# Earlier conditioning path in the first phase, and part of the RWKV operand preparation moved from VectorE to GpSimd

A Trainium2 kernel in raw Bass, reviewed for correctness before it was run.

## The reference

~~~python
import jax, jax.numpy as jnp
from jax import lax
import numpy as np
D_MODEL = 1024
BATCH = 1
SEQ = 128
DEPTH = 1
DEC_BATCH = 1
DEC_SEQ = 512
PAST_LEN = 128
GRID_W = 64
HEAD_DIM = 64
N_Q_HEADS = 8
N_KV_HEADS = 2
GQA_GROUP = N_Q_HEADS // N_KV_HEADS
D_ATTN = N_Q_HEADS * HEAD_DIM
D_KV = N_KV_HEADS * HEAD_DIM
RWKV_HEAD = 64
N_RWKV_HEADS = 8
D_RWKV = N_RWKV_HEADS * RWKV_HEAD
DECAY_LORA = 32
AAA_LORA = 32
GATE_LORA = 96
D_RWKV_IN = 3 * D_RWKV + 2 * DECAY_LORA + 2 * AAA_LORA + GATE_LORA
D_IN = D_ATTN + 2 * D_KV + D_RWKV_IN
D_MIX = D_ATTN + D_RWKV
RWKV_SPLITS = [D_RWKV, 2 * D_RWKV, 3 * D_RWKV, 3 * D_RWKV + 2 * DECAY_LORA, 3 * D_RWKV + 2 * DECAY_LORA + 2 * AAA_LORA]
N_GROUPS = 4
EXPERTS_PER_GROUP = 4
N_EXPERTS = N_GROUPS * EXPERTS_PER_GROUP
TOP_K_FINE = 2
D_EXPERT = 512
Q_BLOCK = 128
ROPE_THETA = 10000.0
NORM_EPS = 1e-6
GN_EPS = 64e-5
DECAY_SCALE = 0.6065306597
kernel_name = 'hymba_gqa_rwkv7_hmoe_diffusion_step'
def rms_norm(x, g):
    xf = x.astype(jnp.float32)
    y = xf * lax.rsqrt(jnp.mean(xf * xf, axis=-1, keepdims=True) + NORM_EPS)
    return (y * g.astype(jnp.float32)).astype(x.dtype)
def modulate(x, g, shift, scale):
    return rms_norm(x, g) * (1 + scale[:, None, :]) + shift[:, None, :]
def rope_2d(x, row, col):
    half = HEAD_DIM // 2
    inv = ROPE_THETA ** (-jnp.arange(0, half, 2, dtype=jnp.float32) / half)
    def rot(xa, pos):
        ang = pos.astype(jnp.float32)[:, None] * inv[None, :]
        cos, sin = jnp.cos(ang), jnp.sin(ang)
        x1, x2 = jnp.split(xa.astype(jnp.float32), 2, axis=-1)
        return jnp.concatenate([x1 * cos - x2 * sin, x1 * sin + x2 * cos], axis=-1)
    return jnp.concatenate([rot(x[..., :half], row), rot(x[..., half:], col)], axis=-1).astype(x.dtype)
def block_attention(q, k, v):
    B, Hk, G, Tq, hd = q.shape
    nb = Tq // Q_BLOCK
    qb = jnp.moveaxis(q.reshape(B, Hk, G, nb, Q_BLOCK, hd), 3, 0)
    scale = HEAD_DIM ** -0.5
    def one(qblk):
        s = jnp.einsum('bkgqd,bksd->bkgqs', qblk, k).astype(jnp.float32) * scale
        p = jax.nn.softmax(s, axis=-1).astype(v.dtype)
        return jnp.einsum('bkgqs,bksd->bkgqd', p, v)
    ob = lax.map(one, qb)
    return jnp.moveaxis(ob, 0, 3).reshape(B, Hk, G, Tq, hd)
def centred_shift(p, mu):
    zero = jnp.zeros_like(p[:, :1])
    prev = jnp.concatenate([zero, p[:, :-1]], axis=1)
    nxt = jnp.concatenate([p[:, 1:], zero], axis=1)
    return p + mu[0] * (prev - p) + mu[1] * (nxt - p)
def rwkv7_scan(r, w, k, v, kk, b, s0, reverse):
    def step(S, inp):
        r_t, w_t, k_t, v_t, kk_t, b_t = inp
        sa = jnp.einsum('bhvk,bhk->bhv', S, kk_t)
        S = S * w_t[:, :, None, :] - sa[..., None] * b_t[:, :, None, :] + v_t[..., None] * k_t[:, :, None, :]
        return S, jnp.einsum('bhvk,bhk->bhv', S, r_t)
    xs = tuple(jnp.moveaxis(a, 1, 0) for a in (r, w, k, v, kk, b))
    S, y = lax.scan(step, s0, xs, reverse=reverse)
    return jnp.moveaxis(y, 0, 1), S
def rwkv7_group(rw, lp, ctx_state):
    B, T, _ = rw.shape
    f32 = jnp.float32
    hd = lambda t: t.reshape(B, T, N_RWKV_HEADS, RWKV_HEAD)
    rw = centred_shift(rw, lp['mu_shift'])
    r, k, v, wd, ad, gd = jnp.split(rw, RWKV_SPLITS, axis=-1)
    decay_logit = lp['w0'] + jnp.einsum('btzl,zlc->btzc', jnp.tanh(wd.reshape(B, T, 2, DECAY_LORA)), lp['w_lora_up'])
    decay = jnp.exp(-DECAY_SCALE * jax.nn.sigmoid(decay_logit.astype(f32)))
    a = jax.nn.sigmoid((lp['a0'] + jnp.einsum('btzl,zlc->btzc', ad.reshape(B, T, 2, AAA_LORA), lp['a_lora_up'])).astype(f32))
    g = jnp.einsum('btl,lc->btc', jax.nn.sigmoid(gd), lp['g_lora_up']).astype(f32)
    r, k, v = r.astype(f32), k.astype(f32), v.astype(f32)
    kk = hd(k * lp['k_k'].astype(f32))
    kk = (kk * lax.rsqrt(jnp.sum(kk * kk, axis=-1, keepdims=True) + 1e-12)).reshape(B, T, D_RWKV)
    k_dir = k[:, :, None, :] * (1.0 + (a - 1.0) * lp['k_a'].astype(f32))
    b_dir = kk[:, :, None, :] * a
    if ctx_state is None:
        s0 = jnp.zeros((B, 2, N_RWKV_HEADS, RWKV_HEAD, RWKV_HEAD), f32)
    else:
        s0 = ctx_state.astype(f32)
    y_f, s_f = rwkv7_scan(hd(r), hd(decay[:, :, 0]), hd(k_dir[:, :, 0]), hd(v), hd(kk), hd(b_dir[:, :, 0]), s0[:, 0], False)
    y_b, s_b = rwkv7_scan(hd(r), hd(decay[:, :, 1]), hd(k_dir[:, :, 1]), hd(v), hd(kk), hd(b_dir[:, :, 1]), s0[:, 1], True)
    y = y_f + y_b
    mean = jnp.mean(y, axis=-1, keepdims=True)
    var = jnp.mean(jnp.square(y - mean), axis=-1, keepdims=True)
    y = ((y - mean) * lax.rsqrt(var + GN_EPS)).reshape(B, T, D_RWKV) * lp['ln_x_g'].astype(f32) + lp['ln_x_b'].astype(f32)
    bonus = jnp.sum(hd(r * k) * lp['r_k'].astype(f32), axis=-1, keepdims=True) * hd(v)
    y = (y + bonus.reshape(B, T, D_RWKV)) * g
    return y.astype(rw.dtype), jnp.stack([s_f, s_b], axis=1)
def token_mixer(h, lp, row, col, ctx_k, ctx_v, ctx_state):
    B, T, _ = h.shape
    proj = jnp.einsum('btd,de->bte', h, lp['w_in'])
    q, k, v, rw = jnp.split(proj, [D_ATTN, D_ATTN + D_KV, D_ATTN + 2 * D_KV], axis=-1)
    q = rms_norm(q.reshape(B, T, N_Q_HEADS, HEAD_DIM), lp['q_norm_g']).transpose(0, 2, 1, 3)
    k = rms_norm(k.reshape(B, T, N_KV_HEADS, HEAD_DIM), lp['k_norm_g'])
    v = v.reshape(B, T, N_KV_HEADS, HEAD_DIM)
    if ctx_k is None:
        keys, vals = k.transpose(0, 2, 1, 3), v.transpose(0, 2, 1, 3)
    else:
        q = rope_2d(q, row, col)
        keys = jnp.concatenate([rope_2d(k.transpose(0, 2, 1, 3), row, col), ctx_k.astype(k.dtype).transpose(0, 2, 1, 3)], axis=2)
        vals = jnp.concatenate([v.transpose(0, 2, 1, 3), ctx_v.astype(v.dtype).transpose(0, 2, 1, 3)], axis=2)
    o = block_attention(q.reshape(B, N_KV_HEADS, GQA_GROUP, T, HEAD_DIM), keys, vals)
    attn_out = o.reshape(B, N_Q_HEADS, T, HEAD_DIM).transpose(0, 2, 1, 3).reshape(B, T, D_ATTN)
    rwkv_out, state = rwkv7_group(rw, lp, ctx_state)
    out = jnp.einsum('btc,cd->btd', jnp.concatenate([attn_out, rwkv_out], axis=-1), lp['w_out'])
    return out, (k, v, state)
def hier_moe(h, lp):
    B, T, D = h.shape
    f32 = jnp.float32
    x = h.reshape(B * T, D)
    lc = jnp.einsum('nd,dg->ng', x, lp['router_c']).astype(f32) + lp['router_c_b'].astype(f32)
    pc = jax.nn.softmax(lc, axis=-1)
    g_idx = jnp.argmax(lc, axis=-1)
    g_hot = jax.nn.one_hot(g_idx, N_GROUPS, dtype=f32)
    g_w = jnp.sum(pc * g_hot, axis=-1, keepdims=True)
    lf = (jnp.einsum('nd,de->ne', x, lp['router_f']).astype(f32) + lp['router_f_b'].astype(f32)).reshape(-1, N_GROUPS, EXPERTS_PER_GROUP)
    lf_sel = jnp.einsum('nge,ng->ne', lf, g_hot)
    top_w, top_i = lax.top_k(jax.nn.softmax(lf_sel, axis=-1), TOP_K_FINE)
    top_w = top_w / jnp.sum(top_w, axis=-1, keepdims=True)
    expert_id = g_idx[:, None] * EXPERTS_PER_GROUP + top_i
    combine = jnp.sum(jax.nn.one_hot(expert_id, N_EXPERTS, dtype=f32) * (g_w * top_w)[..., None], axis=1)
    out = jnp.zeros_like(x)
    for e in range(N_EXPERTS):
        hid = jax.nn.silu(x @ lp['exp_gate'][e]) * (x @ lp['exp_up'][e])
        out = out + combine[:, e:e + 1].astype(x.dtype) * (hid @ lp['exp_down'][e])
    return out.reshape(B, T, D)
def trunk_layer(x, cond, lp, row, col, ctx_k, ctx_v, ctx_state):
    mod = jnp.einsum('bd,de->be', jax.nn.silu(cond), lp['w_mod']) + lp['b_mod']
    sh1, sc1, g1, sh2, sc2, g2 = jnp.split(mod, 6, axis=-1)
    mix, ctx_out = token_mixer(modulate(x, lp['norm1_g'], sh1, sc1), lp, row, col, ctx_k, ctx_v, ctx_state)
    x = x + g1[:, None, :] * mix
    x = x + g2[:, None, :] * hier_moe(modulate(x, lp['norm2_g'], sh2, sc2), lp)
    return x, ctx_out
def setup_inputs(seed: int = 0) -> dict:
    key = jax.random.key(seed)
    ks = iter(jax.random.split(key, 48))
    f32 = jnp.float32
    nrm = lambda shape, s: jax.random.normal(next(ks), shape, f32) * s
    D, L = D_MODEL, DEPTH
    return {
        'x_prompt': nrm((BATCH, SEQ, D), 1.0),
        'x_sample': nrm((DEC_BATCH, DEC_SEQ, D), 1.0),
        'cache_k': nrm((DEC_BATCH, L, PAST_LEN, N_KV_HEADS, HEAD_DIM), 1.0),
        'cache_v': nrm((DEC_BATCH, L, PAST_LEN, N_KV_HEADS, HEAD_DIM), 1.0),
        'state_rwkv': nrm((DEC_BATCH, L, 2, N_RWKV_HEADS, RWKV_HEAD, RWKV_HEAD), 0.3),
        'c': nrm((DEC_BATCH, D), 1.0),
        'c_ctx': nrm((D,), 1.0),
        'w_mod': nrm((L, D, 6 * D), D ** -0.5),
        'b_mod': nrm((L, 6 * D), 0.02),
        'norm1_g': 1.0 + nrm((L, D), 0.02),
        'norm2_g': 1.0 + nrm((L, D), 0.02),
        'w_in': nrm((L, D, D_IN), D ** -0.5),
        'mu_shift': jax.random.uniform(next(ks), (L, 2, D_RWKV_IN), f32, 0.0, 0.5),
        'q_norm_g': 1.0 + nrm((L, HEAD_DIM), 0.02),
        'k_norm_g': 1.0 + nrm((L, HEAD_DIM), 0.02),
        'w0': nrm((L, 2, D_RWKV), 0.5),
        'w_lora_up': nrm((L, 2, DECAY_LORA, D_RWKV), DECAY_LORA ** -0.5),
        'a0': nrm((L, 2, D_RWKV), 0.5),
        'a_lora_up': nrm((L, 2, AAA_LORA, D_RWKV), AAA_LORA ** -0.5),
        'g_lora_up': nrm((L, GATE_LORA, D_RWKV), GATE_LORA ** -0.5),
        'k_k': 0.85 + nrm((L, D_RWKV), 0.02),
        'k_a': 1.0 + nrm((L, D_RWKV), 0.02),
        'r_k': nrm((L, N_RWKV_HEADS, RWKV_HEAD), 0.1),
        'ln_x_g': 1.0 + nrm((L, D_RWKV), 0.02),
        'ln_x_b': nrm((L, D_RWKV), 0.02),
        'w_out': nrm((L, D_MIX, D), D_MIX ** -0.5),
        'router_c': nrm((L, D, N_GROUPS), D ** -0.5),
        'router_c_b': nrm((L, N_GROUPS), 0.01),
        'router_f': nrm((L, D, N_EXPERTS), D ** -0.5),
        'router_f_b': nrm((L, N_EXPERTS), 0.01),
        'exp_gate': nrm((L, N_EXPERTS, D, D_EXPERT), D ** -0.5),
        'exp_up': nrm((L, N_EXPERTS, D, D_EXPERT), D ** -0.5),
        'exp_down': nrm((L, N_EXPERTS, D_EXPERT, D), D_EXPERT ** -0.5),
    }
def reference(x_prompt, x_sample, cache_k, cache_v, state_rwkv, c, c_ctx, w_mod, b_mod, norm1_g, norm2_g, w_in, mu_shift, q_norm_g, k_norm_g, w0, w_lora_up, a0, a_lora_up, g_lora_up, k_k, k_a, r_k, ln_x_g, ln_x_b, w_out, router_c, router_c_b, router_f, router_f_b, exp_gate, exp_up, exp_down):
    rows = x_sample.shape[1] // GRID_W
    row = jnp.repeat(jnp.arange(rows, dtype=jnp.int32), GRID_W)
    col = jnp.tile(jnp.arange(GRID_W, dtype=jnp.int32), rows)
    cond_ctx = c_ctx[None, :]
    y_prompt, y_sample = x_prompt, x_sample
    ks, vs, ss = [], [], []
    for l in range(DEPTH):
        lp = dict(w_mod=w_mod[l], b_mod=b_mod[l], norm1_g=norm1_g[l], norm2_g=norm2_g[l], w_in=w_in[l],
                  mu_shift=mu_shift[l], q_norm_g=q_norm_g[l], k_norm_g=k_norm_g[l], w0=w0[l], w_lora_up=w_lora_up[l],
                  a0=a0[l], a_lora_up=a_lora_up[l], g_lora_up=g_lora_up[l], k_k=k_k[l], k_a=k_a[l], r_k=r_k[l],
                  ln_x_g=ln_x_g[l], ln_x_b=ln_x_b[l], w_out=w_out[l], router_c=router_c[l], router_c_b=router_c_b[l],
                  router_f=router_f[l], router_f_b=router_f_b[l], exp_gate=exp_gate[l], exp_up=exp_up[l], exp_down=exp_down[l])
        y_prompt, (k_l, v_l, s_l) = trunk_layer(y_prompt, cond_ctx, lp, None, None, None, None, None)
        ks.append(k_l)
        vs.append(v_l)
        ss.append(s_l)
        y_sample, _ = trunk_layer(y_sample, c, lp, row, col, cache_k[:, l], cache_v[:, l], state_rwkv[:, l])
    new_cache_k = jnp.stack(ks, axis=1)
    new_cache_v = jnp.stack(vs, axis=1)
    new_state_rwkv = jnp.stack(ss, axis=1)
    return (y_prompt, y_sample, new_cache_k, new_cache_v, new_state_rwkv)
_drawn_inputs = setup_inputs
def setup_inputs(seed=0):
    import zlib
    import numpy as np
    out = dict(_drawn_inputs(seed))
    spreads = {}
    factors = {'state_rwkv': 4.462,
     'q_norm_g': 8.0,
     'k_norm_g': 8.276,
     'k_k': 3.271,
     'ln_x_g': 34.895,
     'ln_x_b': 37.06,
     'router_c_b': 28.974,
     'router_f_b': 78.778,
     'cache_k': 8.0,
     'cache_v': 8.0,
     'norm2_g': 4.031}
    for name, (base, spread) in spreads.items():
        noise = np.random.default_rng([zlib.crc32(name.encode()), seed]).standard_normal(out[name].shape)
        drawn = base * np.exp(spread * noise) if base else spread * noise
        out[name] = __import__('jax').numpy.asarray(drawn.astype(out[name].dtype))
    for name, factor in factors.items():
        out[name] = (out[name] * factor).astype(out[name].dtype)
    return out
~~~

## The kernel before

This version passed the check below.

Parts that the change does not touch are left out, as marked.

~~~python
from contextlib import ExitStack
import numpy as np
import concourse.bass as bass
from concourse import mybir
F32 = mybir.dt.float32
I32 = mybir.dt.int32
ACT = mybir.ActivationFunctionType
ALU = mybir.AluOpType
AX = mybir.AxisListType
P = 128
D = 1024
KT = D // P
T_CTX, T_LAT = 128, 512
T = T_CTX + T_LAT
NTT = T // P
HD = 64
NQ, NKV = 8, 2
D_ATTN = NQ * HD
D_KV = NKV * HD
D_QKV = D_ATTN + 2 * D_KV
PAST = 128
D_RWKV = 512
NC4 = D_RWKV // P
LORA_IN = 128
GATE_LORA = 96
NET = 14
C = 64
NCH = T // C
DS = 0.6065306597
LEVELS = 6
NG, EPG, NE = 4, 4, 16
FE = 512
NT = 25
MIN_TILES = T * 2 // P
EPS = 1e-6
GN_EPS = 64e-5
GRID_W = 64
BIG = 3.0e38
_CONST = {}
# ... lines 40 to 48 left out
NCONST = _const_cols()
def const_table():
# ... lines 51 to 92 left out
    return out
class Chain:
    def __init__(self, eng, sem):
        self.eng, self.sem, self.n = eng, sem, 0
    def __call__(self, ins):
        self.n += 1
        ins.then_inc(self.sem, 1)
        self.eng.wait_ge(self.sem, self.n)
def build(nc, x_prompt, x_sample, cache_k, cache_v, state_rwkv, c, c_ctx, w_mod, b_mod, norm1_g, norm2_g, w_in,
          mu_shift, q_norm_g, k_norm_g, w0, w_lora_up, a0, a_lora_up, g_lora_up, k_k, k_a, r_k, ln_x_g, ln_x_b,
# ... lines 103 to 105 left out
    with ctx:
        phase_sems = []
        def sem(name):
            one = nc.alloc_semaphore(name)
# ... lines 110 to 112 left out
        arena = ctx.enter_context(nc.sbuf_tensor("arena", [P, 53000], F32))
        ps = ctx.enter_context(nc.psum_tensor("ps", [P, 8, 512], F32))
# ... lines 115 to 142 left out
        w0v, a0v = take(2, NC4), take(2, NC4)
        kkv, kav, ka1v, rkv, lngv, lnbv = (take(NC4) for _ in range(6))
        gq, gk = take(HD), take(HD)
        lorabd = take(4, D_RWKV)
# ... lines 147 to 152 left out
        slot_f = take(2, NTT)
        cond2 = take(KT, 2)
        slot_i = ctx.enter_context(nc.sbuf_tensor("slot_i", [P, 2 * NTT], I32))
        eid_i = ctx.enter_context(nc.sbuf_tensor("eid_i", [P, NT + 1], I32))
        CB = top[0]
        rws = view(CB, NET, T)
        qkv = view(CB + NET * T, NTT, D_QKV)
        R = CB + NET * T + NTT * D_QKV
        attn_d = nc.dram_tensor("attn_scratch", (P, NC4 * T), F32, kind="Internal").ap()
        bonus_d = nc.dram_tensor("bonus_scratch", (P, NC4 * T), F32, kind="Internal").ap()
        xg_d = nc.dram_tensor("gathered_tokens", ((NT + 1) * P, D), F32, kind="Internal").ap()
        yg_d = nc.dram_tensor("expert_outputs", (NT * P, D), F32, kind="Internal").ap()
        at = R
        xs = view(at, NTT, D); at += NTT * D
        shift1 = view(at, 2, D); gain1 = view(at + 2 * D, 2, D); at += 4 * D
        ring = view(at, 3, KT, 512); at += 3 * KT * 512
        hT = view(at, KT, T); at += KT * T
        htmp = view(at, 2, D); at += 2 * D
        raw = view(at, 2, T + 4); at += 2 * (T + 4)
        cond = view(at, 2, KT, 2); at += 4 * KT
        modrow = view(at, 2, 512); at += 1024
        junk = htmp
        kcache, vcache = view(at, P), view(at + P, P); at += 2 * P
        chunk_src = [(w_mod[0][:, 512 * j:512 * (j + 1)], 512) for j in range(4)]
        for lo, hi in ((0, 512), (512, 768), (768, 1280), (1280, 1792), (1792, 2304), (2304, 2528)):
            chunk_src.append((w_in[0][:, lo:hi], hi - lo))
        ld_const, ld_x, ld_small, ld_ring0, ld_ring1, ld_ring2 = (
            sem(n) for n in ("ld_const", "ld_x", "ld_small", "ld_ring0", "ld_ring1", "ld_ring2"))
        ld_ring = [ld_ring0, ld_ring1, ld_ring2]
        ring_used, lora_zero, cond_ready, cond_sig = sem("ring_used"), sem("lora_zero"), sem("cond_ready"), sem("cond_sig")
        mu_ready = sem("mu_ready")
        modrow_mm, modrow_ok, bc_mm, bc_ok = sem("modrow_mm"), sem("modrow_ok"), sem("bc_mm"), sem("bc_ok")
        ld_bg = sem("ld_bg")
        ssq_ok, var_ok, std_ok, h_ok, hT_mm, hT_ok = (sem(n) for n in ("ssq_ok", "var_ok", "std_ok", "h_ok", "hT_mm", "hT_ok"))
        qkv_mm, q_ok, kv_ok, rw_mm, raw_ok, shift_ok = (sem(n) for n in ("qkv_mm", "q_ok", "kv_ok", "rw_mm", "raw_ok", "shift_ok"))
        st_cv, raw_zero = sem("st_cv"), sem("raw_zero")
        dve1, act1, pool1 = sem("dve1"), sem("act1"), sem("pool1")
        bmod2 = view(CB + NET * T, 4, 512)
        g1row = view(CB + NET * T + 2048, D)
        assert at <= 53000, at
        def col(v):
            return v.rearrange("(t p) -> p t", p=P)
        small = [
            (mu[:, 0, 0:13], col(mu_shift[0, 0, 0:13 * P])), (mu[:, 1, 0:13], col(mu_shift[0, 1, 0:13 * P])),
            (mu[0:96, 0, 13:14], mu_shift[0, 0, 13 * P:].rearrange("(p a) -> p a", a=1)),
            (mu[0:96, 1, 13:14], mu_shift[0, 1, 13 * P:].rearrange("(p a) -> p a", a=1)),
            (kkv, col(k_k[0])), (kav, col(k_a[0])), (rkv, col(r_k[0].rearrange("h k -> (h k)"))),
            (lngv, col(ln_x_g[0])), (lnbv, col(ln_x_b[0])),
            (gq, q_norm_g[0].partition_broadcast(P)), (gk, k_norm_g[0].partition_broadcast(P)),
            (glora[0:GATE_LORA, :], g_lora_up[0]),
            (router[:, :, 0:NG], router_c[0].rearrange("(k p) n -> p k n", p=P)),
# ... lines 204 to 211 left out
        with nc.Block() as block:
            @block.sync
            def _(sp):
                for n, (src, w) in enumerate(chunk_src):
                    if n >= 3:
                        sp.wait_ge(ring_used, n - 2)
                    sp.dma_start(ring[:, n % 3, :, 0:w], src.rearrange("(k p) n -> p k n", p=P)).then_inc(ld_ring[n % 3], 16)
                    if n == 1:
                        for tt in range(NTT):
                            src_x = x_prompt[0] if tt == 0 else x_sample[0, (tt - 1) * P:tt * P, :]
                            sp.dma_start(xs[:, tt, :], src_x).then_inc(ld_x, 16)
                sp.wait_ge(shift_ok, NET)
                sp.wait_ge(kv_ok, NTT)
                sp.dma_start(new_cache_v[0, 0].rearrange("s h d -> s (h d)"), qkv[:, 0, D_ATTN + D_KV:]).then_inc(st_cv, 16)
                sp.wait_ge(st_cv, 16)
            @block.gpsimd
            def _(pool):
                pool.memset(lorabd, 0.0).then_inc(lora_zero, 1)
                pool.memset(raw, 0.0).then_inc(raw_zero, 1)
            @block.scalar
            def _(act):
                for i, v in enumerate((c_ctx, c[0])):
                    act.dma_start(cond[:, 0, :, i], v.rearrange("(k p) -> p k", p=P), allow_slow_non_contiguous=True).then_inc(ld_bg, 16)
                act.dma_start(const, consts).then_inc(ld_const, 16)
                for j in range(4):
                    act.dma_start(bmod2[0:2, j, :], b_mod[0, 512 * j:512 * (j + 1)].partition_broadcast(2)).then_inc(ld_bg, 16)
                act.dma_start(g1row[0:2, :], norm1_g[0].partition_broadcast(2)).then_inc(ld_bg, 16)
                for dst, src in small:
                    act.dma_start(dst, src, allow_slow_non_contiguous=True).then_inc(ld_small, 16)
                act.wait_ge(lora_zero, 1)
                for z in range(2):
                    act.dma_start(lorabd[32 * z:32 * z + 32, z, :], w_lora_up[0, z]).then_inc(ld_small, 16)
                    act.dma_start(lorabd[64 + 32 * z:96 + 32 * z, 2 + z, :], a_lora_up[0, z]).then_inc(ld_small, 16)
                act.wait_ge(ld_bg, 16 * 7)
                act.activation(cond[:, 1], cond[:, 0], ACT.Sigmoid).then_inc(cond_sig, 1)
                act.wait_ge(ld_x, 16 * NTT)
                ch = Chain(act, act1)
                for tt in range(NTT):
                    ch(act.activation(junk[:, tt % 2, :], xs[:, tt, :], ACT.Square, accum_out=ssq[:, tt:tt + 1]))
                act.wait_ge(var_ok, 1)
                act.activation(rstd, ssq, ACT.Sqrt).then_inc(std_ok, 1)
                n = 0
                for j in range(4):
                    for cc in range(2):
                        act.wait_ge(bc_mm, n + 1)
                        dst = (shift1 if j < 2 else gain1)[:, cc, 512 * (j % 2):512 * (j % 2 + 1)]
                        act.activation(dst, ps[:, 4 + n % 4, :], ACT.Copy).then_inc(bc_ok, 1)
                        n += 1
                for tt in range(NTT):
                    act.wait_ge(hT_mm, tt + 1)
                    b = 2 * (tt % 2)
                    act.activation(hT[:, :, tt * P:(tt + 1) * P],
                                   ps[:, b:b + 2, :].rearrange("p b (k t) -> p (b k) t", t=P), ACT.Copy).then_inc(hT_ok, 1)
                for tt in range(NTT):
                    act.wait_ge(qkv_mm, 2 * tt + 1)
                    act.activation(qkv[:, tt, 0:512], ps[:, 4 + 2 * (tt % 2), :], ACT.Copy).then_inc(q_ok, 1)
                act.wait_ge(ld_small, 16 * (len(small) + 4))
                act.wait_ge(raw_zero, 1)
                for e in range(NET):
                    m = P if e < NET - 1 else GATE_LORA
                    act.wait_ge(rw_mm, e + 1)
                    if e >= 2:
                        act.wait_ge(shift_ok, e - 1)
                    if e == 0:
                        act.wait_ge(mu_ready, 1)
                    act.activation(raw[0:m, e % 2, 1:129], ps[0:m, 2 + e % 2, 0:T_CTX], ACT.Copy)
                    act.activation(raw[0:m, e % 2, 130:642], ps[0:m, e % 2, :], ACT.Copy)
                    act.activation(rws[0:m, e, 0:T_CTX], ps[0:m, 2 + e % 2, 0:T_CTX], ACT.Copy, scale=mu_c0[0:m, e:e + 1])
                    act.activation(rws[0:m, e, T_CTX:], ps[0:m, e % 2, :], ACT.Copy, scale=mu_c0[0:m, e:e + 1]).then_inc(raw_ok, 1)
            @block.vector
            def _(dve):
                ch = Chain(dve, dve1)
                dve.wait_ge(ld_small, 16 * (len(small) + 4))
                ch(dve.memset(mu_c0, 1.0))
                for z in range(2):
                    for m, lo, hi in ((P, 0, NET - 1), (GATE_LORA, NET - 1, NET)):
                        ins = dve.tensor_tensor(mu_c0[0:m, lo:hi], mu_c0[0:m, lo:hi], mu[0:m, z, lo:hi], ALU.subtract)
                        ch(ins) if z == 0 or lo == 0 else ins.then_inc(mu_ready, 1)
                ch(dve.tensor_scalar(ka1v, kav, -1.0, 1.0, ALU.mult, ALU.add))
                dve.wait_ge(cond_sig, 1)
                dve.tensor_tensor(cond2, cond[:, 1], cond[:, 0], ALU.mult).then_inc(cond_ready, 1)
                dve.wait_ge(act1, NTT)
                dve.tensor_scalar(ssq, ssq, 1.0 / D, EPS, ALU.mult, ALU.add).then_inc(var_ok, 1)
                dve.wait_ge(std_ok, 1)
                ch(dve.reciprocal(rstd, rstd))
                dve.wait_ge(ld_bg, 16 * 7)
                for j in range(4):
                    dve.wait_ge(modrow_mm, j + 1)
                    row = modrow[0:2, j % 2, :]
                    if j >= 2:
                        dve.wait_ge(bc_mm, 2 * (j - 1))
                    if j < 2:
                        dve.tensor_tensor(row, ps[0:2, j, :], bmod2[0:2, j, :], ALU.add).then_inc(modrow_ok, 1)
                    else:
                        ch(dve.tensor_tensor(row, ps[0:2, j, :], bmod2[0:2, j, :], ALU.add))
                        dve.scalar_tensor_tensor(row, row, 1.0, g1row[0:2, 512 * (j - 2):512 * (j - 1)],
                                                 ALU.add, ALU.mult).then_inc(modrow_ok, 1)
                dve.wait_ge(bc_ok, 8)
                for tt in range(NTT):
                    cc = 0 if tt == 0 else 1
                    if tt >= 2:
                        dve.wait_ge(hT_mm, tt - 1)
                    ch(dve.scalar_tensor_tensor(htmp[:, tt % 2, :], xs[:, tt, :], rstd[:, tt:tt + 1], gain1[:, cc, :],
                                                ALU.mult, ALU.mult))
# ... lines 316 to 319 left out
                for e in range(NET):
                    m = P if e < NET - 1 else GATE_LORA
                    dve.wait_ge(raw_ok, e + 1)
                    r_, o = raw[0:m, e % 2, :], rws[0:m, e, :]
                    for k, off in ((0, 0), (1, 2)):
                        for (a, b), base in (((0, T_CTX), 0), ((T_CTX, T), T_CTX + 1)):
                            ins = dve.scalar_tensor_tensor(o[:, a:b], r_[:, base + off:base + off + b - a],
                                                           mu[0:m, k, e:e + 1], o[:, a:b], ALU.mult, ALU.add)
                            if k == 1 and a:
# ... lines 329 to 332 left out
            def _(pe):
                pe.wait_ge(cond_ready, 1)
                for j in range(4):
                    pe.wait_ge(ld_ring[j % 3], 16 * (j // 3 + 1))
                    for k in range(KT):
                        mm = pe.matmul(ps[0:2, j, :], cond2[:, k, :], ring[:, j % 3, k, :], start=(k == 0), stop=(k == KT - 1))
                    mm.then_inc(modrow_mm, 1)
                    pe.wait_ge(modrow_mm, j + 1)
                    pe.nop().then_inc(ring_used, 1)
                pe.wait_ge(ld_const, 16)
                n = 0
                for j in range(4):
                    pe.wait_ge(modrow_ok, j + 1)
                    for cc in range(2):
                        if n >= 4:
                            pe.wait_ge(bc_ok, n - 3)
                        pe.matmul(ps[:, 4 + n % 4, :], sel[0:2, cc, :], modrow[0:2, j % 2, :], start=True, stop=True).then_inc(bc_mm, 1)
                        n += 1
                for tt in range(NTT):
# ... lines 352 to 372 left out
                pe.wait_ge(qkv_mm, 2 * NTT)
                pe.nop().then_inc(ring_used, 1)
                pe.nop().then_inc(ring_used, 1)
                for e in range(NET):
                    n = 6 + e // 4
# ... lines 378 to 387 left out
                    if e % 4 == 3:
                        pe.wait_ge(rw_mm, e + 1)
                        pe.nop().then_inc(ring_used, 1)
        at = R
        sq = view(at, NTT, 640)
# ... lines 393 to 403 left out
        SC = HD ** -0.5
        z_set, z_filled = sem("z_set"), sem("z_filled")
        units = [(tt, h) for tt in range(NTT) for h in range(NQ)]
        (sq_ok, hss_ok, hstd_ok, qn_ok, kc_out, tp_mm, tp_ok, s_mm, max_ok, exp_ok, pt_mm, pt_ok, pv_mm, at_ok,
         aT_mm, aT_ok, st_aT, dve2, act2) = (sem(n) for n in (
             "sq_ok", "hss_ok", "hstd_ok", "qn_ok", "kc_out", "tp_mm", "tp_ok", "s_mm", "max_ok", "exp_ok", "pt_mm",
             "pt_ok", "pv_mm", "at_ok", "aT_mm", "aT_ok", "st_aT", "dve2", "act2"))
        with nc.Block() as block:
            @block.sync
            def _(sp):
# ... lines 414 to 422 left out
                sp.wait_ge(z_filled, 32)
            @block.gpsimd
            def _(pool):
                pool.memset(zrow, 0.0).then_inc(z_set, 1)
            @block.vector
            def _(dve):
                ch = Chain(dve, dve2)
                dve.wait_ge(sq_ok, 1)
                ch(dve.tensor_reduce(hss.rearrange("p a b -> p (a b)"), sq.rearrange("p a (h d) -> p (a h) d", d=HD), AX.X, ALU.add))
# ... lines 432 to 512 left out
            def _(pe):
# ... lines 514 to 525 left out
                def scores(n):
# ... lines 527 to 532 left out
                    if tt == 0:
                        mm = pe.matmul(ps[:, b, 0:P], q_, kT[r, 0:P], start=True, stop=True)
                    else:
                        pe.matmul(ps[:, b, :], q_, kT[r, P:T], start=True, stop=True)
                        mm = pe.matmul(ps[:, b + 1, 0:P], q_, kT[r, T:T + PAST], start=True, stop=True)
                    mm.then_inc(s_mm, 1)
                def transposes(n):
# ... lines 540 to 560 left out
                scores(0)
                for n in range(len(units)):
                    if n + 1 < len(units):
                        scores(n + 1)
                    transposes(n)
                    if n >= 1:
                        values(n - 1)
                values(len(units) - 1)
                for tt in range(NTT):
                    pe.wait_ge(at_ok, min(len(units), NQ * (tt + 1)))
                    if tt >= 2:
                        pe.wait_ge(aT_ok, tt - 1)
                    for j in range(4):
                        mm = pe.transpose(ps[:, tt % 2, j * P:(j + 1) * P], attn[:, tt, j * P:(j + 1) * P], ident)
                    mm.then_inc(aT_mm, 1)
        chm = view(R, 2, 4, NC4, T)
        bonus = view(R + 8 * NC4 * T, NC4, T)
        at = R + 9 * NC4 * T
        t_cs, t_csm, t_e, t_em, t_ei, t_kd, t_b, t_x, t_rk = (view(at + i * T, T) for i in range(9)); at += 9 * T
        ksq = view(at, NC4, T)
        assert at + NC4 * T <= 53000, at
        A_, R_, B_, K_ = range(4)
        vt = view(CB + NET * T, NCH, NC4, C)
        vt_mm, vt_ok = sem("vt_mm"), sem("vt_ok")
        lora_in, gate_in = rws[:, 12, :], rws[:, 13, :]
        (lact_ok, wl_mm, sig_ok, kk_ok, ksq_ok, n_mm, n_ok, nstd_ok, rk_ok, bo_mm, bo_ok, cs_ok, csm_ok, exps_ok,
         ops_done, st_bo, dve3, act3) = (sem(n) for n in (
             "lact_ok", "wl_mm", "sig_ok", "kk_ok", "ksq_ok", "n_mm", "n_ok", "nstd_ok", "rk_ok", "bo_mm", "bo_ok",
             "cs_ok", "csm_ok", "exps_ok", "ops_done", "st_bo", "dve3", "act3"))
        def two_banks(b, m=P):
            return ps[0:m, b:b + 2, 0:T // 2]
        def halves(v):
            return v.rearrange("p (b n) -> p b n", b=2)
        with nc.Block() as block:
            @block.sync
            def _(sp):
                sp.wait_ge(bo_ok, NC4)
                sp.dma_start(bonus_d, bonus.rearrange("p a t -> p (a t)")).then_inc(st_bo, 16)
                sp.wait_ge(st_bo, 16)
            @block.tensor
            def _(pe):
                pe.wait_ge(lact_ok, 1)
                n = 0
                for c4 in range(NC4):
                    for j in range(4):
                        if n >= 2:
                            pe.wait_ge(sig_ok, n - 1)
                        for hf in range(2):
                            mm = pe.matmul(ps[:, 2 * (n % 2) + hf, 0:T // 2], lorabd[:, j, c4 * P:(c4 + 1) * P],
                                           lora_in[:, hf * T // 2:(hf + 1) * T // 2], start=True, stop=True)
                        mm.then_inc(wl_mm, 1)
                        n += 1
                for ch_i in range(NCH):
                    b = 2 * (ch_i % 2)
                    if ch_i >= 2:
                        pe.wait_ge(vt_ok, ch_i - 1)
                    else:
                        pe.wait_ge(sig_ok, 4 * NC4)
                    for j in range(NC4):
                        for p in range(2):
                            r_ = slice(64 * p, 64 * p + 64)
                            mm = pe.matmul(ps[r_, b, j * C:(j + 1) * C], rws[r_, 8 + j, ch_i * C:(ch_i + 1) * C], istack[r_, :], start=True, stop=True)
                    mm.then_inc(vt_mm, 1)
                for c4 in range(NC4):
# ... lines 625 to 627 left out
                    for hf in range(2):
                        mm = pe.matmul(ps[:, 4 + hf, 0:T // 2], blockones, ksq[:, c4, hf * T // 2:(hf + 1) * T // 2], start=True, stop=True)
                    mm.then_inc(n_mm, 1)
                    pe.wait_ge(rk_ok, c4 + 1)
                    if c4 >= 1:
                        pe.wait_ge(bo_ok, c4)
                    for hf in range(2):
                        mm = pe.matmul(ps[:, 6 + hf, 0:T // 2], blockones, t_rk[:, hf * T // 2:(hf + 1) * T // 2], start=True, stop=True)
                    mm.then_inc(bo_mm, 1)
            @block.scalar
            def _(act):
                ch = Chain(act, act3)
                ch(act.activation(gate_in[0:GATE_LORA, :], gate_in[0:GATE_LORA, :], ACT.Sigmoid))
                act.activation(lora_in[0:64, :], lora_in[0:64, :], ACT.Tanh).then_inc(lact_ok, 1)
                n = 0
                for c4 in range(NC4):
                    for j in range(4):
                        act.wait_ge(wl_mm, n + 1)
                        dst = chm[:, j % 2, B_ if j < 2 else K_, c4, :]
                        bias = (w0v if j < 2 else a0v)[:, j % 2, c4:c4 + 1]
                        act.activation(halves(dst), two_banks(2 * (n % 2)), ACT.Sigmoid, bias=bias).then_inc(sig_ok, 1)
                        n += 1
                for ch_i in range(NCH):
# ... lines 651 to 655 left out
                for c4 in range(NC4):
                    for z in (1, 0):
                        act.wait_ge(csm_ok, n + 1)
                        act.activation(t_e, t_cs, ACT.Exp, scale=-DS)
                        act.activation(t_em, t_csm, ACT.Exp, scale=-DS)
                        act.activation(t_ei, t_cs, ACT.Exp, scale=DS)
                        last = C - 1 if z == 0 else 0
                        act.activation(pc_all[:, z, c4, :], t_cs.rearrange("p (c t) -> p c t", t=C)[:, :, last],
                                       ACT.Exp, scale=-DS).then_inc(exps_ok, 1)
                        n += 1
            @block.vector
            def _(dve):
                ch = Chain(dve, dve3)
                for c4 in range(NC4):
                    kk = chm[:, 0, A_, c4, :]
                    ch(dve.tensor_scalar(kk, rws[:, 4 + c4, :], kkv[:, c4:c4 + 1], None, ALU.mult))
                    dve.tensor_tensor(ksq[:, c4, :], kk, kk, ALU.mult).then_inc(ksq_ok, 1)
                    if c4 >= 1:
                        dve.wait_ge(bo_mm, c4)
                    dve.scalar_tensor_tensor(t_rk, rws[:, c4, :], rkv[:, c4:c4 + 1], rws[:, 4 + c4, :], ALU.mult, ALU.mult).then_inc(rk_ok, 1)
                    dve.wait_ge(n_mm, c4 + 1)
                    dve.tensor_scalar(halves(ksq[:, c4, :]), two_banks(4), 1e-12, None, ALU.add).then_inc(n_ok, 1)
                    dve.wait_ge(bo_mm, c4 + 1)
                    dve.tensor_tensor(halves(bonus[:, c4, :]), two_banks(6), halves(rws[:, 8 + c4, :]), ALU.mult).then_inc(bo_ok, 1)
                dve.wait_ge(nstd_ok, 1)
                ch(dve.reciprocal(ksq, ksq))
                ch(dve.tensor_tensor(chm[:, 0, A_], chm[:, 0, A_], ksq, ALU.mult))
                dve.wait_ge(sig_ok, 4 * NC4)
                n = 0
                for c4 in range(NC4):
                    kk, r_, k_ = chm[:, 0, A_, c4, :], rws[:, c4, :], rws[:, 4 + c4, :]
                    for z in (1, 0):
                        sig, rate = chm[:, z, B_, c4, :], chm[:, z, K_, c4, :]
                        if n >= 1:
                            dve.wait_ge(exps_ok, n)
                        if z == 0:
                            ch(dve.tensor_tensor_scan(t_cs, scanmask, sig, 0.0, ALU.mult, ALU.add))
                        else:
                            ch(dve.tensor_tensor_scan(t_x, scanmask, sig, 0.0, ALU.mult, ALU.add))
                            x3 = t_x.rearrange("p (c t) -> p c t", t=C)
                            ch(dve.tensor_tensor(t_cs.rearrange("p (c t) -> p c t", t=C),
                                                 x3[:, :, C - 1:C].to_broadcast([P, NCH, C]), x3, ALU.subtract))
                            ch(dve.tensor_tensor(t_cs, t_cs, sig, ALU.add))
                        dve.tensor_tensor(t_csm, t_cs, sig, ALU.subtract).then_inc(csm_ok, 1)
                        dve.tensor_tensor(t_b, kk, rate, ALU.mult)
                        ch(dve.tensor_scalar(t_kd, rate, kav[:, c4:c4 + 1], ka1v[:, c4:c4 + 1], ALU.mult, ALU.add))
                        ch(dve.tensor_tensor(t_kd, t_kd, k_, ALU.mult))
                        dve.wait_ge(exps_ok, n + 1)
                        dve.tensor_tensor(chm[:, z, B_, c4, :], t_b, t_ei, ALU.mult)
                        dve.tensor_tensor(chm[:, z, K_, c4, :], t_kd, t_ei, ALU.mult)
                        dve.tensor_tensor(chm[:, z, R_, c4, :], r_, t_e, ALU.mult)
                        ch(dve.tensor_tensor(chm[:, z, A_, c4, :], kk, t_em, ALU.mult))
                        n += 1
        with nc.Block() as block:
            @block.gpsimd
            def _(pool):
                nc.clear_and_free_semaphores(phase_sems)
        at = CB
        bdin = view(at, 2, 2, NC4, P); at += 4 * NC4 * P
        ari = view(at, 2, NC4, 3, C); at += 6 * NC4 * C
        ars = view(at, 2, 2, NC4, C); at += 4 * NC4 * C
        assert at <= CB + 8 * T
        at = CB + NET * T + NCH * NC4 * C
        S = view(at, 2, NC4, C); at += 2 * NC4 * C
        Vc = view(at, 2, NC4, C); at += 2 * NC4 * C
        assert at <= R
        at = R + 8 * NC4 * T
        HC = 2 * NC4 * C
# ... lines 724 to 730 left out
        N_CTX = T_CTX // C
        spans = ((0, N_CTX, 0), (T_CTX, T_LAT // C, N_CTX))
        LV = LEVELS - 1
        def sems(*names):
            return [[sem(f"{n}_{d}") for d in ("fwd", "bwd")] for n in names]
        (bdg, bds, lm_ok, xt1_ok, gB, gK, lg_mm4, w_mm, xt_mm, xq_mm, rhs_mm, u_mm, y_mm, sn_mm, lt_ok, rb_ok, rk_ok,
         vc_ok, x1_tmp, x1_ok, z_ok, xt_ok, xc_ok, rh_ok, uc_ok, y_ok, s_add, s_ok) = sems(
            "bd_bk", "ar_seq", "lm_ok", "xt1_ok", "gram_b", "gram_k", "gram_l", "w_mm", "xt_mm", "xq_mm", "rhs_mm", "u_mm",
            "y_mm", "sn_mm", "lt_ok", "rb_ok", "rk_ok", "vc_ok", "x1_tmp", "x1_ok", "z_ok", "xt_ok", "xc_ok", "rh_ok",
            "uc_ok", "y_ok", "s_add", "s_ok")
        zero4, half_ok, ld_state, st_state, so_mm, si_mm, so_ok, si_ok = (sem(n) for n in (
            "zero4", "half_ok", "ld_state", "st_state", "state_out_mm", "state_in_mm", "state_out_ok", "state_in_ok"))
        settled = sem("settled")
        GB, GK = 0, 2
        W4, X4 = 4, 6
        def start_counts(eng, *pairs):
            for pair in pairs:
                for one in pair:
                    eng.nop().then_inc(one, 1)
        def settle(eng):
            eng.nop().then_inc(settled, 1)
        def quarter(bank):
            return ps[:, bank, 0:NC4 * C].rearrange("p (j n) -> p j n", j=NC4)
# ... lines 754 to 762 left out
        with nc.Block() as block:
            @block.sync
            def _(sp):
# ... lines 766 to 772 left out
                sp.wait_ge(st_state, 64)
            @block.gpsimd
            def _(pool):
                pool.memset(bdin, 0.0).then_inc(zero4, 1)
# ... lines 777 to 781 left out
                for t0, n, s0 in spans:
                    with pool.Fori(0, n) as i:
                        s = i + s0
                        tok = chunks(pool, i, t0, n)
                        for z in range(2):
                            pool.wait_ge(gK[z], s + 1)
                            pool.wait_ge(lg_mm4[z], s + 1)
                            for p in range(2):
                                settle(pool)
                                r_ = slice(64 * p, 64 * p + 64)
                                ins = pool.tensor_copy(bdin[r_, z, :, :, 64 * p:64 * p + 64].rearrange("p a j t -> p (a j) t"),
                                                       chm[r_, z, 2:4, :, bass.ds(tok[z], C)].rearrange("p a j t -> p (a j) t"))
                                ins.then_inc(half_ok, 1)
                                pool.wait_ge(half_ok, s * 4 + 2 * z + p + 1)
                            settle(pool)
                            for a in range(2):
                                ins = pool.tensor_copy(ari[:, z, :, a, :], chm[:, z, a, :, bass.ds(tok[z], C)])
                            ins.then_inc(bdg[z], 1)
                        def level(z, l):
# ... lines 801 to 810 left out
                        for l in range(2, LEVELS):
                            for z in range(2):
                                level(z, l)
                                if l == 2:
                                    pool.wait_ge(y_mm[z], s + 1)
                                    settle(pool)
                                    pool.tensor_copy(ars[:, z].rearrange("p a j t -> p (a j) t"),
                                                     chm[:, z, 0:2, :, bass.ds(tok[z], C)].rearrange("p a j t -> p (a j) t")).then_inc(bds[z], 1)
            @block.tensor
            def _(pe):
                pe.wait_ge(zero4, 4)
                start_counts(pe, gB, gK, lg_mm4, w_mm, xt_mm, xq_mm, rhs_mm, u_mm, y_mm, sn_mm)
                def product(bank, z, terms):
                    settle(pe)
                    for j in range(NC4):
                        for k, (lhs, rhs) in enumerate(terms):
                            for p in range(2):
                                r_ = rhs if rhs is istack else rhs[:, j]
                                mm = pe.matmul(ps[64 * p:64 * p + 64, bank + z, j * C:(j + 1) * C], rows(lhs[:, j], p), rows(r_, p),
                                               start=(k == 0), stop=(k == len(terms) - 1))
                    return mm
                for t0, n, s0 in spans:
# ... lines 833 to 845 left out
                    with pe.Fori(0, n) as i:
                        s = i + s0
                        for z in range(2):
# ... lines 849 to 851 left out
                            for bank, a, free, done in ((GB, 0, rb_ok, gB), (GK, 1, rk_ok, gK)):
                                pe.wait_ge(free[1 - z], prev + 1)
                                for j in range(NC4):
                                    mm = pe.matmul(ps[:, bank + j // 2, (j % 2) * 3 * C:(j % 2 + 1) * 3 * C], bdin[:, z, a, j],
                                                   ari[:, z, j].rearrange("p a n -> p (a n)"), start=True, stop=True)
                                mm.then_inc(done[z], 1)
                            pe.wait_ge(s_ok[z], s + 1)
                            settle(pe)
                            for j in range(NC4):
                                for p in range(2):
                                    mm = pe.matmul(ps[64 * p:64 * p + 64, W4 + z, j * C:(j + 1) * C], rows(ari[:, z, j, 0], p),
                                                   rows(bdin[:, z, 0, j], p)[:, 64 * p:64 * p + 64], start=True, stop=True)
                            mm.then_inc(lg_mm4[z], 1)
                        for l in range(1, LEVELS):
# ... lines 866 to 981 left out
        XS = 53000 - NTT * D
# ... lines 983 to 1013 left out
        with nc.Block() as block:
# ... lines 1015 to 1070 left out
            def _(pe):
                def mod_chunk(j):
# ... lines 1073 to 1078 left out
                    pe.wait_ge(mr_mm, j + 1)
                    pe.nop().then_inc(used2, 1)
                def mod_rows(j):
                    pe.wait_ge(mr_ok, j + 1)
                    for cc in range(2):
                        n = 2 * j + cc
                        if n >= 2:
                            pe.wait_ge(mb_ok, n - 1)
                        pe.matmul(ps[:, 6 + n % 2, :], sel[0:2, cc, :], modrow2[0:2, j % 2, :], start=True, stop=True).then_inc(mb_mm, 1)
                def turn(c4):
                    if c4 >= 1:
# ... lines 1090 to 1271 left out
        PAIRS = (NT - 1) // 2
        def pairs_used(eng):
            return eng.value_load(eid_i[0:1, NT:NT + 1], min_val=MIN_TILES // 2, max_val=PAIRS)
        with nc.Block() as block:
# ... lines 1276 to 1301 left out
            def _(pe):
# ... lines 1303 to 1328 left out
                for one in (xgT_mm, u6_mm, y6_mm):
                    pe.nop().then_inc(one, 1)
                x_turn(0, 0, 16)
                gate_up(0, 0, 32)
# ... lines 1333 to 1349 left out
            def _(act):
                def sigmoid(i):
                    act.wait_ge(g6_mm, i + 1)
                    act.activation(sg, ps[:, GA, :], ACT.Sigmoid).then_inc(sg_ok, 1)
                def x_out(i):
                    act.wait_ge(xgT_mm, i + 2)
# ... lines 1356 to 1366 left out
                pairs = pairs_used(act)
                act.nop().then_inc(yo_a, 1)
                act.nop().then_inc(y_st[0], 16)
                act.nop().then_inc(y_st[1], 16)
                x_out(0)
                sigmoid(0)
# ... lines 1373 to 1385 left out
                act.wait_ge(y_st[1], pairs * 16 + 16)
                act.nop().then_inc(all_stored, 1)
            @block.vector
            def _(dve):
# ... lines 1390 to 1399 left out
                pairs = pairs_used(dve)
                dve.nop().then_inc(yo_v, 1)
                hidden(0)
                with dve.Fori(0, PAIRS) as j:
# ... lines 1404 to 1436 left out
_INS = ['x_prompt', 'x_sample', 'cache_k', 'cache_v', 'state_rwkv', 'c', 'c_ctx', 'w_mod', 'b_mod', 'norm1_g',
# ... lines 1438 to 1440 left out
_OUTS = [((1, T_CTX, D), 'float32'), ((1, T_LAT, D), 'float32'), ((1, 1, T_CTX, NKV, HD), 'float32'),
         ((1, 1, T_CTX, NKV, HD), 'float32'), ((1, 1, 2, 8, HD, HD), 'float32')]
def kernel(**inputs):
# ... lines 1444 to 1449 left out
    for name in _INS + ['consts']:
        a = const_table() if name == 'consts' else _np.ascontiguousarray(inputs[name])
        arrays[f"in_{name}_dram"] = a
        args.append(nc.dram_tensor(f"in_{name}_dram", a.shape, _mybir.dt.from_np(a.dtype), kind="ExternalInput").ap())
    for i, (shape, dtype) in enumerate(_OUTS):
        dt = _mybir.dt.from_np(_np.dtype(dtype))
        args.append(nc.dram_tensor(f"out_{i}_dram", shape, dt, kind="ExternalOutput").ap())
# ... lines 1457 to 1460 left out
~~~

## The change

The condition vectors get a load semaphore of their own, so that the SiLU and the first modulation matmuls start without waiting for the bias rows and the long list of small loads. In the RWKV preparation phase, `kk * rate` and the `k_dir` product move to the idle GpSimd engine. GpSimd runs up to two trips ahead of VectorE: `t_b` is double buffered and `k_dir` is built in place over `rate`. VectorE keeps the scans and the four final multiplications.

~~~diff
--- before.py
+++ after.py
@@ -181,9 +181,9 @@
         ld_ring = [ld_ring0, ld_ring1, ld_ring2]
         ring_used, lora_zero, cond_ready, cond_sig = sem("ring_used"), sem("lora_zero"), sem("cond_ready"), sem("cond_sig")
         mu_ready = sem("mu_ready")
         modrow_mm, modrow_ok, bc_mm, bc_ok = sem("modrow_mm"), sem("modrow_ok"), sem("bc_mm"), sem("bc_ok")
-        ld_bg = sem("ld_bg")
+        ld_bg, ld_cond = sem("ld_bg"), sem("ld_cond")
         ssq_ok, var_ok, std_ok, h_ok, hT_mm, hT_ok = (sem(n) for n in ("ssq_ok", "var_ok", "std_ok", "h_ok", "hT_mm", "hT_ok"))
         qkv_mm, q_ok, kv_ok, rw_mm, raw_ok, shift_ok = (sem(n) for n in ("qkv_mm", "q_ok", "kv_ok", "rw_mm", "raw_ok", "shift_ok"))
         st_cv, raw_zero = sem("st_cv"), sem("raw_zero")
         dve1, act1, pool1 = sem("dve1"), sem("act1"), sem("pool1")
@@ -230,21 +230,21 @@
                 pool.memset(raw, 0.0).then_inc(raw_zero, 1)
             @block.scalar
             def _(act):
                 for i, v in enumerate((c_ctx, c[0])):
-                    act.dma_start(cond[:, 0, :, i], v.rearrange("(k p) -> p k", p=P), allow_slow_non_contiguous=True).then_inc(ld_bg, 16)
+                    act.dma_start(cond[:, 0, :, i], v.rearrange("(k p) -> p k", p=P), allow_slow_non_contiguous=True).then_inc(ld_cond, 16)
                 act.dma_start(const, consts).then_inc(ld_const, 16)
                 for j in range(4):
                     act.dma_start(bmod2[0:2, j, :], b_mod[0, 512 * j:512 * (j + 1)].partition_broadcast(2)).then_inc(ld_bg, 16)
                 act.dma_start(g1row[0:2, :], norm1_g[0].partition_broadcast(2)).then_inc(ld_bg, 16)
+                act.wait_ge(ld_cond, 32)
+                act.activation(cond[:, 1], cond[:, 0], ACT.Sigmoid).then_inc(cond_sig, 1)
                 for dst, src in small:
                     act.dma_start(dst, src, allow_slow_non_contiguous=True).then_inc(ld_small, 16)
                 act.wait_ge(lora_zero, 1)
                 for z in range(2):
                     act.dma_start(lorabd[32 * z:32 * z + 32, z, :], w_lora_up[0, z]).then_inc(ld_small, 16)
                     act.dma_start(lorabd[64 + 32 * z:96 + 32 * z, 2 + z, :], a_lora_up[0, z]).then_inc(ld_small, 16)
-                act.wait_ge(ld_bg, 16 * 7)
-                act.activation(cond[:, 1], cond[:, 0], ACT.Sigmoid).then_inc(cond_sig, 1)
                 act.wait_ge(ld_x, 16 * NTT)
                 ch = Chain(act, act1)
                 for tt in range(NTT):
                     ch(act.activation(junk[:, tt % 2, :], xs[:, tt, :], ACT.Square, accum_out=ssq[:, tt:tt + 1]))
@@ -280,22 +280,22 @@
                     act.activation(rws[0:m, e, T_CTX:], ps[0:m, e % 2, :], ACT.Copy, scale=mu_c0[0:m, e:e + 1]).then_inc(raw_ok, 1)
             @block.vector
             def _(dve):
                 ch = Chain(dve, dve1)
+                dve.wait_ge(cond_sig, 1)
+                dve.tensor_tensor(cond2, cond[:, 1], cond[:, 0], ALU.mult).then_inc(cond_ready, 1)
                 dve.wait_ge(ld_small, 16 * (len(small) + 4))
                 ch(dve.memset(mu_c0, 1.0))
                 for z in range(2):
                     for m, lo, hi in ((P, 0, NET - 1), (GATE_LORA, NET - 1, NET)):
                         ins = dve.tensor_tensor(mu_c0[0:m, lo:hi], mu_c0[0:m, lo:hi], mu[0:m, z, lo:hi], ALU.subtract)
                         ch(ins) if z == 0 or lo == 0 else ins.then_inc(mu_ready, 1)
                 ch(dve.tensor_scalar(ka1v, kav, -1.0, 1.0, ALU.mult, ALU.add))
-                dve.wait_ge(cond_sig, 1)
-                dve.tensor_tensor(cond2, cond[:, 1], cond[:, 0], ALU.mult).then_inc(cond_ready, 1)
                 dve.wait_ge(act1, NTT)
                 dve.tensor_scalar(ssq, ssq, 1.0 / D, EPS, ALU.mult, ALU.add).then_inc(var_ok, 1)
                 dve.wait_ge(std_ok, 1)
                 ch(dve.reciprocal(rstd, rstd))
-                dve.wait_ge(ld_bg, 16 * 7)
+                dve.wait_ge(ld_bg, 16 * 5)
                 for j in range(4):
                     dve.wait_ge(modrow_mm, j + 1)
                     row = modrow[0:2, j % 2, :]
                     if j >= 2:
@@ -575,9 +575,10 @@
                     mm.then_inc(aT_mm, 1)
         chm = view(R, 2, 4, NC4, T)
         bonus = view(R + 8 * NC4 * T, NC4, T)
         at = R + 9 * NC4 * T
-        t_cs, t_csm, t_e, t_em, t_ei, t_kd, t_b, t_x, t_rk = (view(at + i * T, T) for i in range(9)); at += 9 * T
+        t_cs, t_csm, t_e, t_em, t_ei, t_x, t_rk = (view(at + i * T, T) for i in range(7)); at += 7 * T
+        t_b = view(at, 2, T); at += 2 * T
         ksq = view(at, NC4, T)
         assert at + NC4 * T <= 53000, at
         A_, R_, B_, K_ = range(4)
         vt = view(CB + NET * T, NCH, NC4, C)
@@ -586,8 +587,9 @@
         (lact_ok, wl_mm, sig_ok, kk_ok, ksq_ok, n_mm, n_ok, nstd_ok, rk_ok, bo_mm, bo_ok, cs_ok, csm_ok, exps_ok,
          ops_done, st_bo, dve3, act3) = (sem(n) for n in (
              "lact_ok", "wl_mm", "sig_ok", "kk_ok", "ksq_ok", "n_mm", "n_ok", "nstd_ok", "rk_ok", "bo_mm", "bo_ok",
              "cs_ok", "csm_ok", "exps_ok", "ops_done", "st_bo", "dve3", "act3"))
+        kd_ok, b_used, pool3 = sem("kd_ok"), sem("b_used"), sem("pool3")
         def two_banks(b, m=P):
             return ps[0:m, b:b + 2, 0:T // 2]
         def halves(v):
             return v.rearrange("p (b n) -> p b n", b=2)
@@ -596,8 +598,23 @@
             def _(sp):
                 sp.wait_ge(bo_ok, NC4)
                 sp.dma_start(bonus_d, bonus.rearrange("p a t -> p (a t)")).then_inc(st_bo, 16)
                 sp.wait_ge(st_bo, 16)
+            @block.gpsimd
+            def _(pool):
+                ch = Chain(pool, pool3)
+                pool.wait_ge(sig_ok, 4 * NC4)
+                pool.wait_ge(kk_ok, 1)
+                n = 0
+                for c4 in range(NC4):
+                    for z in (1, 0):
+                        rate = chm[:, z, K_, c4, :]
+                        if n >= 2:
+                            pool.wait_ge(b_used, n - 1)
+                        ch(pool.tensor_tensor(t_b[:, n % 2], chm[:, 0, A_, c4, :], rate, ALU.mult))
+                        ch(pool.tensor_scalar(rate, rate, kav[:, c4:c4 + 1], ka1v[:, c4:c4 + 1], ALU.mult, ALU.add))
+                        pool.tensor_tensor(rate, rate, rws[:, 4 + c4, :], ALU.mult).then_inc(kd_ok, 1)
+                        n += 1
             @block.tensor
             def _(pe):
                 pe.wait_ge(lact_ok, 1)
                 n = 0
@@ -679,12 +696,13 @@
                     dve.tensor_tensor(halves(bonus[:, c4, :]), two_banks(6), halves(rws[:, 8 + c4, :]), ALU.mult).then_inc(bo_ok, 1)
                 dve.wait_ge(nstd_ok, 1)
                 ch(dve.reciprocal(ksq, ksq))
                 ch(dve.tensor_tensor(chm[:, 0, A_], chm[:, 0, A_], ksq, ALU.mult))
+                dve.nop().then_inc(kk_ok, 1)
                 dve.wait_ge(sig_ok, 4 * NC4)
                 n = 0
                 for c4 in range(NC4):
-                    kk, r_, k_ = chm[:, 0, A_, c4, :], rws[:, c4, :], rws[:, 4 + c4, :]
+                    kk, r_ = chm[:, 0, A_, c4, :], rws[:, c4, :]
                     for z in (1, 0):
                         sig, rate = chm[:, z, B_, c4, :], chm[:, z, K_, c4, :]
                         if n >= 1:
                             dve.wait_ge(exps_ok, n)
@@ -696,14 +714,12 @@
                             ch(dve.tensor_tensor(t_cs.rearrange("p (c t) -> p c t", t=C),
                                                  x3[:, :, C - 1:C].to_broadcast([P, NCH, C]), x3, ALU.subtract))
                             ch(dve.tensor_tensor(t_cs, t_cs, sig, ALU.add))
                         dve.tensor_tensor(t_csm, t_cs, sig, ALU.subtract).then_inc(csm_ok, 1)
-                        dve.tensor_tensor(t_b, kk, rate, ALU.mult)
-                        ch(dve.tensor_scalar(t_kd, rate, kav[:, c4:c4 + 1], ka1v[:, c4:c4 + 1], ALU.mult, ALU.add))
-                        ch(dve.tensor_tensor(t_kd, t_kd, k_, ALU.mult))
                         dve.wait_ge(exps_ok, n + 1)
-                        dve.tensor_tensor(chm[:, z, B_, c4, :], t_b, t_ei, ALU.mult)
-                        dve.tensor_tensor(chm[:, z, K_, c4, :], t_kd, t_ei, ALU.mult)
+                        dve.wait_ge(kd_ok, n + 1)
+                        dve.tensor_tensor(chm[:, z, B_, c4, :], t_b[:, n % 2], t_ei, ALU.mult).then_inc(b_used, 1)
+                        dve.tensor_tensor(rate, rate, t_ei, ALU.mult)
                         dve.tensor_tensor(chm[:, z, R_, c4, :], r_, t_e, ALU.mult)
                         ch(dve.tensor_tensor(chm[:, z, A_, c4, :], kk, t_em, ALU.mult))
                         n += 1
         with nc.Block() as block:
~~~

## The check

The check is the build for the chip, then a run in the instruction-level simulator with its race detector on. The run must end, and the outputs must be finite and agree with the reference within bounds. The ways it can end:

A. it passes
B. a data race: two accesses to the same memory (SBUF, PSUM or DRAM) that nothing orders, a PSUM bank conflict among them
C. a semaphore race: a wait that different increments can meet, or an increment or clear that is not ordered with a wait and can change what the wait sees
D. deadlock or hang: instructions wait on each other for ever, whether the build finds the cycle, the simulator stops, or the run times out
E. NaN or inf turns up in an output or on the way
F. wrong values: finite, but they differ from the reference by more than the check allows
G. a read of memory that was never written or still holds another tile's data, or an access out of bounds
H. the build refuses the kernel: no space, an operand or instruction that the hardware rules do not allow, or a check of the builder such as low-precision accumulation
I. the chip stops the program with an error

## The review, before the run

**In-place `kk` (highest risk).** At z = 0, VectorE overwrites `chm[:, 0, A_, c4, :]`, which GpSimd reads as `kk`.
- The write comes after `dve.wait_ge(kd_ok, n + 1)`. `kd_ok` rises on GpSimd's third instruction of trip n, and `Chain` has already waited for the first, which is the one that reads `kk`.
- The z order is (1, 0) on both engines, so the z = 1 trip reads `kk` before it is replaced. Later GpSimd trips read other `c4` slices.
- The normalised `kk` is published by `dve.nop().then_inc(kk_ok, 1)`. A nop alone would not signal completion, but the preceding `ch(...)` has waited for the multiplication.

**`rate` built in place.** ACT writes it, and GpSimd waits `sig_ok` 16, the full total of 4 × 4 increments. The `t_b` product reads the raw rate, and both rewrites follow chained waits. The Trainium skill's GPSIMD reference says consecutive Pool instructions are not a barrier between cores. Here each dependent pair has a wait. The third instruction is unchained, but the next trip touches another `rate` slice and the other `t_b` half. VectorE reads `rate` only after `kd_ok`.

**`t_b` ring.** GpSimd trip n writes half n % 2 after `pool.wait_ge(b_used, n - 1)` for n ≥ 2. VectorE's trip n − 2 brings `b_used` to n − 1 on the instruction that reads that half. For n = 2 the wait is 1, and for n = 7 it is 6. `kd_ok` reaches 8 against a last wait of 8. GpSimd trip n needs only VectorE trip n − 2, so there is no cycle. Neither `kk_ok` nor `sig_ok` depends on GpSimd.

**Removed VectorE chains.** The two chained `t_kd` instructions used to separate the `t_csm` subtraction, which reads `sig`, from the overwrite of `chm[:, z, B_, ...]`. That order now comes from `dve.wait_ge(exps_ok, n + 1)`. ACT reaches `exps_ok` only after `csm_ok`, which that subtraction raises. Reuse of `t_e`, `t_em` and `t_ei` is still closed by the chained last multiplication before the next `csm_ok`.

**Space.** Seven T plus two T equals the former nine T, so `ksq` does not move and the assert holds. `t_kd` has no use left in the shown code. The four final products are mutually disjoint.

**First-phase semaphores.** `ld_cond` gets two DMAs and is waited at 32. `ld_bg` gets four bias rows and one gain row and is waited at 80. Both waits are the full total, so no partial DMA count can satisfy them. VectorE reads `cond[:, 0]` through load, ACT and `cond_sig`, the same transitive path as before.

**Lost transitive order.** ACT no longer waits on `ld_bg`, yet `bmod2` and `g1row` lie under `qkv`, which ACT writes later. VectorE waits for 80 before any `modrow_ok`, PE waits for `modrow_ok`, and ACT waits for `bc_mm`, so the order survives. `cond_ready` no longer implies `ld_small`. The PE code shown reads `cond2`, `ring`, `sel` and `modrow` in this phase, each with its own wait, and `lorabd` only in a later block. ACT keeps its `ld_small` and `mu_ready` waits before using `mu_c0`.

**Startup deadlock.** VectorE waits first on `cond_sig`. ACT raises it after loads it has already issued and before its `lora_zero` wait, so nothing circles. `act1` and `dve1` counts do not change.

**Operands and numerics.** GpSimd uses fp32 SBUF operands with [P, 1] scalars and touches no PSUM. `kav` and `ka1v` were finished in an earlier block. The arithmetic is the same multiplication, multiply-add and multiplication. Port sharing with VectorE costs only time.

**Semaphore clearing.** The four new semaphores come from `sem(...)`, as the others do. They are cleared after the block in which all their increments finish: VectorE has waited for the last `kd_ok`, and its final chain follows the last `b_used`.

**Least trusted:** the `kk`, `rate` and `t_b` handoff, with `pool.tensor_scalar` taking two pointer scalars as the residual build risk.

A 90%, B 4%, C 1%, D 1%, E 0.5%, F 1%, G 0.5%, H 1.5%, I 0.5%.

Forecast: A.

## The result

The version passed the check.

## Which parts matter

Each of these was run through the same check:

- the change without its part at lines 239 to 246 (from `for dst, src in small:`) of the kernel before: deadlocked ("DeadlockException: Deadlock detected! / simulate(): machine quiescent with 23 timeline(s) still parked — deadlock: /   core 0 I-120: parked on SemWait { wait: SyncWait { sync_type: semaphore, id: 115, ant_name: Some("ld_bg"), wait_mode: sem_ge_imm, wait_value: Some(112), wait_reg: None }, receive_overhead_ns: 8 }")

## Why

**The `ld_bg` split is the one place where a run decides.** In the new code ACT increments `ld_bg` with four bias rows and one gain row, 5 × 16 = 80. The two condition loads go to `ld_cond`, 2 × 16 = 32. The remaining waits are `dve.wait_ge(ld_bg, 16 * 5)` and `act.wait_ge(ld_cond, 32)`. Each equals its semaphore's full total, so each can be met, and only once all its loads have landed.

With the part at lines 239 to 246 left out, the program deadlocked. The message names `ld_bg` and `wait_value: Some(112)`, which is the old `act.wait_ge(ld_bg, 16 * 7)`. In code order the five increments come first in ACT's stream, the waiter comes later in the same stream, and no engine raises `ld_bg` after it. So there is no holder that could still act: the total stops 32 short, by exactly the two loads that moved. Moving the increments and correcting the waits must therefore go together. Keeping 112 on VectorE would hang by the same count (not run).

**The condition path has no cycle.** ACT issues the condition loads, waits for them and raises `cond_sig` before `act.wait_ge(lora_zero, 1)`. VectorE's new first wait, `dve.wait_ge(cond_sig, 1)`, therefore depends on nothing VectorE does. PE's `pe.wait_ge(cond_ready, 1)` follows from it.

**`bmod2` and `g1row` still die before `qkv` is written.** They share memory with `qkv`. With ACT's wait dropped, the order rests on the chain VectorE's 80 → `modrow_ok` → PE's `bc_mm` → ACT.

**`kk` is read before it is replaced.** VectorE's z = 0 trip writes `chm[:, 0, A_, c4, :]`, the slice GpSimd reads. GpSimd's read is chained and precedes the instruction that raises `kd_ok`. VectorE waits `dve.wait_ge(kd_ok, n + 1)` before its four products. The order `for z in (1, 0)` also matters: with z = 0 first, GpSimd's z = 1 trip could read a `kk` already multiplied by `t_em` (not run).

**`rate` is rewritten in place.** GpSimd starts after `pool.wait_ge(sig_ok, 4 * NC4)`, all 16 sigmoids. The `t_b` product and the first rewrite are each chained. Without the chain on the product, no semaphore would order its read of `rate` with the rewrite (not run).

**The `t_b` ring has two halves.** GpSimd's trip n waits `b_used` ≥ n − 1 for n ≥ 2. VectorE's trip n − 2 brings the count to n − 1 on the instruction that reads that half. Trip 2 waits for 1 and trip 7 waits for 6. A wait of n − 2 would let a half be overwritten while it is still to be read (not run).

**The removed VectorE chains had a side effect.** They stood between the `t_csm` subtraction, which reads `sig`, and the overwrite of `chm[:, z, B_, ...]`. The path `csm_ok` → ACT → `dve.wait_ge(exps_ok, n + 1)`, which the old code had too, now carries that order alone.

The pass covers the whole change together. Only the `ld_bg` part was taken away, so no run shows that any single GpSimd wait is necessary. Nor does the left-out run settle whether the early sigmoid stayed in; the count falls short either way. No run shows a gain in time.

## On a chip

No chip run is shown. The Trainium skill's GPSIMD Engine Reference says completion of one Pool instruction does not hold back the next across cores; the code puts a wait between each dependent pair, so this ordering should carry over. How much the two-input VectorE and GpSimd instructions block each other on the shared SBUF ports, and so whether the move saves time, stays open.

## The review in hindsight

The forecast was right. Its first-phase step decided the place that a run later confirmed: it counted `ld_cond` as "two DMAs and is waited at 32" and `ld_bg` as "four bias rows and one gain row and is waited at 80", and noted that ACT no longer waits on `ld_bg`. The left-out run fails with ACT's old wait for 112 still in place.

It also looked for orders that the removed waits had supplied by the way. It found `bmod2` and `g1row` under `qkv`, and the `t_csm` read before the `B_` overwrite, and closed each with a named chain of semaphores.

It gave least trust to the `kk`, `rate` and `t_b` handoff. The pass agrees with its closing of that place, though no run takes that handoff apart. Its one slip is small: the `exps_ok` wait that it says now orders the `B_` overwrite stood in the old code too.

## What to carry to other kernels

When some loads move from one semaphore to another, add up the increments left on the old one and check every wait on it, on every engine: a single wait still at the old total hangs the kernel, as the left-out run showed. When a wait or a chained instruction is removed, list the accesses it ordered by the way and find what orders them now. When dependent work moves to GpSimd, check that a wait or an explicit drain stands between each dependent pair of its instructions; in this code it is a semaphore wait.
